# A change to a kernel

A Trainium2 kernel in Tile for eight cores. Each change is traced through the code before it is run; then its result is given, and at the end why.

## The inputs

From the reference program:

~~~python
D_MODEL = 2048
BATCH = 1
SEQ = 512
DEPTH = 1
CHUNK = 64
Q_BLOCK = 128
HEAD_DIM = 64
N_HEADS_DIFF = D_MODEL // (4 * HEAD_DIM)
N_HEADS_SB = D_MODEL // (4 * HEAD_DIM)
N_HEADS_CH = D_MODEL // (4 * HEAD_DIM)
DIFF_WIDTH = N_HEADS_DIFF * 2 * HEAD_DIM
SB_WIDTH = N_HEADS_SB * HEAD_DIM
CH_WIDTH = N_HEADS_CH * HEAD_DIM
MIX_WIDTH = DIFF_WIDTH + SB_WIDTH + CH_WIDTH
QKV_WIDTH = 3 * MIX_WIDTH
LEFT_CHUNKS = 8
BAND = (LEFT_CHUNKS + 1) * CHUNK
MAX_REL = 128
N_REL = (CHUNK - 1) + MAX_REL + 1
D_FF = 5632
CONV_WIDTH = 3
NORM_EPS = 1e-6
SUBLN_EPS = 1e-5
kernel_name = 'hybrid_chunk_causal_diff_sb_band_encoder'
_drawn_inputs = setup_float32
def setup_float32(seed: int = 0) -> dict:
    key = jax.random.key(0)
    ks = jax.random.split(key, 20)
    def nrm(k, shape, scale):
        return jax.random.normal(k, shape, jnp.float32) * scale
    def gain(k, shape):
        return 1.0 + nrm(k, shape, 0.05)
    return {
        'x': nrm(ks[0], (BATCH, SEQ, D_MODEL), 1.0),
        'attn_norm': gain(ks[1], (DEPTH, D_MODEL)),
        'w_qkv': nrm(ks[2], (DEPTH, D_MODEL, QKV_WIDTH), D_MODEL ** -0.5),
        'lambda_q1': nrm(ks[3], (DEPTH, HEAD_DIM), 0.1),
        'lambda_k1': nrm(ks[4], (DEPTH, HEAD_DIM), 0.1),
        'lambda_q2': nrm(ks[5], (DEPTH, HEAD_DIM), 0.1),
        'lambda_k2': nrm(ks[6], (DEPTH, HEAD_DIM), 0.1),
        'diff_subln': gain(ks[7], (DEPTH, 2 * HEAD_DIM)),
        'sb_norm': gain(ks[8], (DEPTH, N_HEADS_SB, HEAD_DIM)),
        'rel_bias': nrm(ks[9], (DEPTH, N_HEADS_CH, N_REL), 0.2),
        'ch_norm': gain(ks[10], (DEPTH, N_HEADS_CH, HEAD_DIM)),
        'w_o': nrm(ks[11], (DEPTH, MIX_WIDTH, D_MODEL), MIX_WIDTH ** -0.5),
        'ffn_norm': gain(ks[12], (DEPTH, D_MODEL)),
        'w_gate': nrm(ks[13], (DEPTH, D_MODEL, D_FF), D_MODEL ** -0.5),
        'w_up': nrm(ks[14], (DEPTH, D_MODEL, D_FF), D_MODEL ** -0.5),
        'conv_w': nrm(ks[15], (DEPTH, CONV_WIDTH, D_FF), CONV_WIDTH ** -0.5),
        'conv_b': nrm(ks[16], (DEPTH, D_FF), 0.02),
        'w_down': nrm(ks[17], (DEPTH, D_FF, D_MODEL), D_FF ** -0.5),
        'final_norm': gain(ks[18], (D_MODEL,)),
    }
def setup_float32(seed=0):
    import zlib
    import numpy as np
    out = dict(_drawn_inputs(seed))
    spreads = {}
    factors = {'lambda_q1': 4.379,
     'lambda_k1': 3.175,
     'lambda_q2': 64.0,
     'sb_norm': 2.939,
     'ch_norm': 2.73,
     'conv_b': 6.856,
     'diff_subln': 4.242,
     'ffn_norm': 3.115}
    for name, (base, spread) in spreads.items():
        noise = np.random.default_rng([zlib.crc32(name.encode()), seed]).standard_normal(out[name].shape)
        drawn = base * np.exp(spread * noise) if base else spread * noise
        out[name] = jnp.asarray(drawn.astype(out[name].dtype))
    for name, factor in factors.items():
        out[name] = (out[name] * factor).astype(out[name].dtype)
    return out
def setup_inputs():
    return {k: jnp.asarray(v).astype(jnp.bfloat16) for k, v in setup_float32(0).items()}
~~~

## The kernel

This version passes the check below. Parts that the changes do not touch are left out, as marked.

~~~python
import numpy as np
import concourse.bass as bass
from concourse import mybir
BF = mybir.dt.bfloat16
F32 = mybir.dt.float32
ACT = mybir.ActivationFunctionType
ALU = mybir.AluOpType
AX = mybir.AxisListType
GROUPS = [list(range(8))]
CORES = ("core_a", "core_b", "hbm")
NEG = -30000.0
def input_shard_spec():
# ... lines 13 to 25 left out
def _alibi_table():
    p = np.arange(128)[:, None]
    j = np.arange(512)[None, :]
    dist = np.abs(p - j + 384).astype(np.float32)
    tab = np.stack([-(2.0 ** (-(h + 1))) * dist for h in range(8)]).astype(np.float32)
# ... lines 31 to 36 stand in the diff
    pid = SP.partition_id()
    pid_g = PL.partition_id()
    out = outs[0][0]
    x = ins["x"][0]
    alibi_dram = nc.inline_tensor(_alibi_table(), name="alibi_table")
    relrow_dram = nc.dram_tensor("relrow_scratch", [1, 640], BF)
    SC.preload_act_table_set("natural_log_exp_and_others")
    P = tc.sbuf_pool(name="persist", bufs=1)
# ... lines 45 to 54 stand in the diff
    wd6 = pp.tile([64, 8, 256], BF, name="wd6")
    ygd = [pp.tile([128, 8, 256], BF, name=f"ygd{h}") for h in range(2)]
    ygs = [pp.tile([128, 8, 256], BF, name=f"ygs{h}") for h in range(2)]
    xg = [[pp.tile([128, 8, 256 + 4 * m], BF, name=f"xg{h}_{m}") for m in range(2)] for h in range(2)]
    x1T = pp.tile([128, 2, 512], BF, name="x1T")
    xsend = [[pp.tile([128, 256 + 4 * m], BF, name=f"xsend{h}_{m}") for m in range(2)] for h in range(2)]
    ph1_cm = tc.sbuf_pool(name="ph1", bufs=1)
    p1 = ph1_cm.__enter__()
    w1 = p1.tile([128, 16, 2, 3, 64], BF, name="w1")
    w2 = p1.tile([128, 16, 3, 128], BF, name="w2")
    wd_flat = wd[:].rearrange("p r t d -> p (r t d)")
    x0 = p1.tile([128, 2, 2048], BF, name="x0")
    xs = [x0[:], wd_flat[:, 0:4096].rearrange("p (b d) -> p b d", b=2)]
    hT = [p1.tile([128, 16, 256], BF, name=f"hT{h}") for h in range(2)]
    xcol = p1.tile([128, 4, 256], BF, name="xcol")
# ... lines 70 to 73 left out
    ident = pp.tile([128, 128], BF, name="ident")
# ... lines 75 to 79 left out
    nones = pp.tile([128, 128], BF, name="nones")
    DVE.memset(nones[:], -1.0)
    negU = pp.tile([128, 128], BF, name="negU")
    PL.affine_select(out=negU[:], in_=nones[:], pattern=[[-1, 128]], compare_op=ALU.is_ge, fill=0.0, base=0, channel_multiplier=1)
    ones_b = pp.tile([128, 128], BF, name="ones_b")
    DVE.memset(ones_b[:], 1.0)
    ones_d = pp.tile([128, 128], BF, name="ones_d")
    DVE.memset(ones_d[:], 1.0 / 128)
    ones_s = pp.tile([128, 128], BF, name="ones_s")
# ... lines 89 to 91 left out
    onec = pp.tile([128, 1], BF, name="onec")
# ... lines 93 to 95 left out
    eps6 = pp.tile([128, 1], F32, name="eps6")
    DVE.memset(eps6[:], 1e-6)
    eps5 = pp.tile([128, 1], F32, name="eps5")
# ... lines 99 to 114 left out
    SC.dma_start(out=grow[:], in_=ins["attn_norm"][0].rearrange("(k p) -> k p", p=128))
    relb = pp.tile([2, 96], BF, name="relb")
    SC.dma_start(out=relb[:], in_=ins["rel_bias"][0, 0].rearrange("(a p) -> a p", p=96))
# ... lines 118 to 124 left out
    alibi = pp.tile([128, 512], BF, name="alibi")
# ... lines 126 to 132 left out
    for i, n in enumerate(("lambda_q1", "lambda_k1", "lambda_q2", "lambda_k2")):
# ... lines 134 to 136 left out
        cv = ins["conv_w"][0, j, :] if j < 3 else ins["conv_b"][0, :]
        PL.dma_start(out=prow[6 + 5 * j:11 + 5 * j, :], in_=cv[0:640].rearrange("(t p) -> t p", p=128))
    PL.dma_start(out=prow[26:29, 0:64], in_=ins["conv_w"][0, :, 640:704])
# ... lines 140 to 146 stand in the diff
    def cw(j, t, m):
        c = 6 + 5 * j + t if t < 5 else 26 + j
        return prm[0:m, c:c + 1]
    prm = pp.tile([128, 32], F32, name="prm")
    neglam = pp.tile([128, 1], F32, name="neglam")
# ... lines 152 to 158 stand in the diff
        lam2 = pp.tile([128, 2, 64], F32, name="lam2")
        l2 = DVE.tensor_tensor(lam2[:], lamv[:, 0:4:2, :], lamv[:, 1:4:2, :], ALU.mult)
        tc.add_manual_dep(l2.ins, after2.ins.name, mybir.DependencyInfo(mybir.DependencyClass.NoSync, mybir.DependencyReason.DATA), reason="order")
        lams = pp.tile([128, 2], F32, name="lams")
        DVE.tensor_reduce(lams[:], lam2[:], AX.X, ALU.add)
        lame = pp.tile([128, 2], F32, name="lame")
        SC.activation(lame[:], lams[:], ACT.Exp)
        DVE.tensor_tensor(neglam[:], lame[:, 1:2], lame[:, 0:1], ALU.subtract)
        DVE.tensor_scalar(neglam[:], neglam[:], -0.2, None, ALU.add)
        DVE.tensor_scalar(gy_f[:, 0:1], prm[:, 2:3], 0.8, None, ALU.mult)
        DVE.tensor_copy(gy_f[:, 1:2], prm[:, 3:4])
    qbc = p1.tile([128, 2, 512], BF, name="qbc")
    qa = p1.tile([128, 2, 512], BF, name="qa")
    for q in (qbc, qa):
        DVE.memset(q[64:128, 0, :], 0.0)
        DVE.memset(q[0:64, 1, :], 0.0)
    kbc = p1.tile([128, 512], BF, name="kbc")
    ka = p1.tile([128, 512], BF, name="ka")
    vbc = p1.tile([128, 4, 2, 64], BF, name="vbc")
    va = p1.tile([128, 4, 128], BF, name="va")
# ... lines 179 to 197 stand in the diff
            SC.activation(wd_flat[:, 4096 + b * 2048:6144 + b * 2048], xs[h][:, b, :], ACT.Square, accum_out=ssq[:, b:b + 1])
# ... lines 199 to 213 stand in the diff
                lq, lk = w2[:, k, 0, :], w2[:, k, 1, :]
            st, sp = k == 0, k == 15
# ... lines 216 to 223 stand in the diff
    def qkv_evac(h, g, qk, vv):
        q, kk, v = (qbc, kbc, vbc) if g == 1 else (qa, ka, va)
        cs = slice(h * 256, h * 256 + 256)
        lo, hi = slice(0, 64), slice(64, 128)
        DVE.scalar_tensor_tensor(q[lo, 0, cs], qk[lo, 0, :], 0.125, rb2[h][lo], ALU.mult, ALU.mult)
        if g == 1:
            DVE.tensor_tensor(kk[lo, cs], qk[hi, 0, :], rb2[h][hi], ALU.mult)
            DVE.scalar_tensor_tensor(q[hi, 1, cs], qk[lo, 1, :], 0.125, rb2[h][lo], ALU.mult, ALU.mult)
            d = DVE.tensor_tensor(kk[hi, cs], qk[hi, 1, :], rb2[h][hi], ALU.mult)
        else:
            DVE.scalar_tensor_tensor(q[hi, 1, cs], qk[hi, 0, :], 0.125, rb2[h][hi], ALU.mult, ALU.mult)
            d = DVE.tensor_tensor(kk[:, cs], qk[:, 1, :], rb2[h][:], ALU.mult)
        for b in range(2):
            o = v[:, 2 * h + b]
            if g == 1:
                o = o.rearrange("p s c -> p (s c)")
# ... lines 240 to 254 stand in the diff
        DVE.memset(relrow[:], 1.0)
        DVE.tensor_copy(relrow[:, 383:575], relp[:])
        DVE.tensor_scalar(relrow[:, 0:383], relrow[:, 0:383], relrow[:, 383:384], None, ALU.mult)
        DVE.tensor_scalar(relrow[:, 575:640], relrow[:, 575:640], relrow[:, 574:575], None, ALU.mult)
        SC.dma_start(out=relrow_dram[:, :], in_=relrow[:])
        band = pp.tile([128, 512], BF, name="band")
        src = relrow_dram[0:1, 0:512]
# ... lines 262 to 327 stand in the diff
        def scores():
            for m, q in enumerate(maps):
                s, j = tiles[m]
                PE.matmul(s[:, j, :], q[:, i * 128:(i + 1) * 128], kk[:, 0:W], start=j == 0, stop=False, skip_group_check=True)
                PE.matmul(s[:, j, :], flipm[:], table[:, 384 - i * 128:512], start=False, stop=True, skip_group_check=True)
                if not joint:
                    DVE.tensor_reduce(negm[:, m:m + 1], s[:, 0, :], AX.X, ALU.max, negate=True)
            if joint:
                DVE.tensor_reduce(negm[:, 0:nm], tiles[0][0][:], AX.X, ALU.max, negate=True)
            for m in range(nm):
                s, j = tiles[m]
                SC.activation(e[:, m, :W], s[:, j, :], ACT.Exp, bias=negm[:, m:m + 1], accum_out=ls[:, m:m + 1])
            rl = p1.tile([128, 2], F32, name=name + "r", tag=name + "r", bufs=2)
            DVE.reciprocal(rl[:, 0:nm], ls[:, 0:nm])
            if nm == 2:
                DVE.tensor_tensor(rl[:, 1:2], rl[:, 1:2], neglam[:], ALU.mult)
            for m in range(nm):
                DVE.tensor_scalar(dg[:, m, :], ident[:], rl[:, m:m + 1], None, ALU.mult)
        def normalise():
            first = True
            for kb in range(i + 1):
                for m in range(nm):
                    PE.matmul(pt[:, kb * 128:(kb + 1) * 128], e[:, m, kb * 128:(kb + 1) * 128], dg[:, m, :], start=first, stop=True, skip_group_check=True)
                    first = False
            if nm == 2:
                DVE.tensor_copy(pts[:, :W], pt)
# ... lines 354 to 400 stand in the diff
        def send(dst, src, sem):
            inc = cc.remote_dma_broadcast_einops(dst[:], src[:], remote_sem=sem, repeat="R p f -> S p R f")
            cc.wait_inc(sem, inc, acquire=[dst[:]])
        class OutProj:
# ... lines 405 to 449 stand in the diff
                tc.add_manual_dep(d.ins, paced[-n].ins.name, mybir.DependencyInfo(mybir.DependencyClass.Sync, mybir.DependencyReason.DATA), reason="pace")
            paced.append(d)
        SP.dma_start(out=xcol[:], in_=x[:, bass.ds(pid * 256, 256)].rearrange("(b p) d -> p b d", p=128))
        wo_d = ins["w_o"][0]
        SP.dma_start(out=wo[:, 0:8, :], in_=wo_d[0:1024, :].rearrange("(r p) d -> p r d", p=128))
        SP.dma_start(out=wo[0:64, 8:16, :], in_=wo_d[1024:1536, :].rearrange("(r p) d -> p r d", p=64))
        SP.dma_start(out=wo[64:128, 8:16, :], in_=wo_d[1536:2048, :].rearrange("(r p) d -> p r d", p=64))
        for c in range(8):
            rows, ks = slice(c * 256, (c + 1) * 256), slice(2 * c, 2 * c + 2)
# ... lines 459 to 533 stand in the diff
    actg = [[p2.tile([128 if t < 5 else 64, 8, 256], BF, name=f"ag{h}_{t}") for t in range(6)] for h in range(2)]
    og = [p2.tile([128, 8, 258], BF, name=f"og{i}") for i in range(4)]
    with tc.collective(replica_groups=GROUPS, shared_outs=[t[:] for a in actg for t in a] + [t[:] for t in og], sems=16) as cc:
        def send2(dst, src, sem):
            inc = cc.remote_dma_broadcast_einops(dst[:], src[:], remote_sem=sem, repeat="R p f -> S p R f")
            cc.wait_inc(sem, inc, acquire=[dst[:]])
        halo = [p2.tile([128, 2], BF, name=f"halo{t}") for t in range(6)]
        def ffn_act(h, t, gu):
            m = 128 if t < 5 else 64
            g = p2.tile([128, 2, 258], BF, name="gs", tag="gs", bufs=3)
# ... lines 544 to 549 left out
            else:
                DVE.tensor_tensor(g[0:64, 0, 2:258], gu[0:64, 0, :], rb2[h][0:64], ALU.mult)
                DVE.tensor_tensor(g[0:64, 1, 2:258], gu[64:128, 0, :], rb2[h][64:128], ALU.mult)
            if h == 0:
                DVE.tensor_copy(halo[t][0:m, :], g[0:m, 0, 256:258])
            c = p2.tile([128, 256], BF, name="cs", tag="cs", bufs=3)
            DVE.tensor_scalar(c[0:m], g[0:m, 0, 2:258], cw(2, t, m), None, ALU.mult)
            DVE.scalar_tensor_tensor(c[0:m], g[0:m, 0, 1:257], cw(1, t, m), c[0:m], ALU.mult, ALU.add)
            DVE.scalar_tensor_tensor(c[0:m], g[0:m, 0, 0:256], cw(0, t, m), c[0:m], ALU.mult, ALU.add)
            s = p2.tile([128, 256], BF, name="ss", tag="ss", bufs=3)
            SC.activation(s[0:m], c[0:m], ACT.Silu, bias=cw(3, t, m))
            a = p2.tile([128, 256], BF, name="as", tag="as", bufs=6)
            DVE.tensor_tensor(a[0:m], s[0:m], g[0:m, 1, 2:258], ALU.mult)
            send2(actg[h][t], a[0:m], cc.sems[h * 6 + t])
# ... lines 564 to 570 stand in the diff
                    PE.matmul(dn[:], actg[h][t][:, r, cs], wd[:, r, t, :], start=first, stop=False)
                    first = False
            for m in range(2):
                PE.matmul(dn[:, m * 128:(m + 1) * 128], x1T[:, m, i * 128:(i + 1) * 128], ident[:], start=False, stop=False, skip_group_check=True)
            for r in range(8):
                PE.matmul(dn[:], actg[h][5][:, r, cs], wd6[:, r, :], start=False, stop=r == 7)
            os_ = p2.tile([128, 258], BF, name="os", tag="os", bufs=2)
            jk = p2.tile([128, 256], BF, name="jk", tag="jk", bufs=2)
            sf = p2.tile([128, 1], F32, name="sf", tag="sf", bufs=2)
            SC.activation(jk[:], dn[:], ACT.Square, accum_out=sf[:])
            DVE.tensor_copy(os_[:, 256:257], sf[:])
            DVE.tensor_tensor(os_[:, 257:258], sf[:], os_[:, 256:257], ALU.subtract)
            DVE.tensor_tensor(os_[:, 0:256], dn[:], gfin[:], ALU.mult)
            send2(og[i], os_, cc.sems[12 + i])
        def final_tile(i):
            st = p2.tile([128, 1], F32, name="fst", tag="fst", bufs=2)
            DVE.tensor_reduce(st[:], og[i][:, :, 256:258], AX.XY, ALU.add)
            DVE.tensor_scalar(st[:], st[:], 1.0 / 2048, 1e-6, ALU.mult, ALU.add)
            PL.tensor_tensor(st[:], st[:], nhalf[:, 0:1], ALU.pow)
            o = p2.tile([128, 8, 256], BF, name="fo", tag="fo", bufs=2)
            DVE.tensor_scalar(o[:, 0:5, :], og[i][:, 0:5, 0:256], st[:], None, ALU.mult)
            SC.activation(o[:, 5:8, :], og[i][:, 5:8, 0:256], ACT.Copy, scale=st[:])
# ... lines 593 to 603 stand in the diff
                if i:
                    final_tile(i - 1)
# ... lines 606 to 609 left out
~~~

## The check

Each version is built for the chip and then run in the instruction-level simulator with its race detector on. The run must end, and the outputs must be finite and agree with the reference within bounds. A version can fail by a data race, a semaphore race, a deadlock, NaN or inf, wrong values, a read of memory that it has not written, or a refusal by the build. The simulator fills memory that was never written with NaN and refuses most reads of bytes that still belong to an earlier tile. Tile gives a tile its slot at its first write; tiles of one tag take their slots in the order in which the code first writes them, while other ready work may be reordered; a deadlock over slots is found when the kernel is built. The race detector takes semaphore waits and drains, with what follows from them, as order. Queue order serves between TensorE's matmuls and transposes, except in the row-tile case below; on another engine it does not order a compute instruction's write after an earlier compute instruction's read, whatever the distance. It also counts as data races, when nothing orders them, two engines on one PSUM bank and 32-partition quadrant, reads included; two matmuls from different row tiles of one tiling mode into one bank and quadrant; and two Pool instructions in which different Q7 cores both read or both write the same 16 partitions, the cores being counted from each operand's start partition. A wait on an engine's compute instruction covers its earlier compute instructions. Most reads of SBUF or PSUM bytes last written under another tensor's name are refused, padding included.

## Change 1, to the kernel above

~~~diff
--- before.py
+++ after.py
@@ -31,6 +31,45 @@
     mask = (j - 384) // 64 > p // 64
     tab = np.where(mask[None], np.float32(NEG), tab)
     return tab.reshape(8 * 128, 512)
+def interleave(chains, banks):
+    now, free, events = 0.0, banks, {}
+    live = [[g, 0.0, next(g)] for g in chains]
+    while live:
+        moved = True
+        while moved:
+            moved = False
+            for c in list(live):
+                while c[2] is not None and c[2][0] != "burst":
+                    kind, arg = c[2][0], c[2][1]
+                    if kind == "wait":
+                        if arg not in events:
+                            break
+                        c[1] = max(c[1], events[arg])
+                    elif kind == "take":
+                        if free < arg:
+                            break
+                        free -= arg
+                        c[1] = max(c[1], now)
+                    elif kind == "give":
+                        free += arg
+                    elif kind == "set":
+                        events[arg] = c[1] + c[2][2]
+                    elif kind == "lat":
+                        c[1] += arg
+                    c[2] = next(c[0], None)
+                    moved = True
+                if c[2] is None:
+                    live.remove(c)
+        ready = [c for c in live if c[2][0] == "burst"]
+        if not ready:
+            assert not live, [c[2] for c in live]
+            break
+        c = next((c for c in ready if c[1] <= now), None) or min(ready, key=lambda c: c[1])
+        now = max(now, c[1]) + c[2][1]
+        c[1] = now
+        c[2] = next(c[0], None)
+        if c[2] is None:
+            live.remove(c)
 def kernel(tc, ins, outs):
     nc = tc.nc
     PE, DVE, SC, PL, SP = nc.tensor, nc.vector, nc.scalar, nc.gpsimd, nc.sync
@@ -45,10 +84,8 @@
     pp = P.__enter__()
     psA_cm = tc.psum_pool(name="ps", bufs=1)
     ps = psA_cm.__enter__()
-    def bankA(shape, dt=F32, name="pa"):
-        return ps.tile(shape, dt, tag="A", bufs=3, name=name)
-    def bankG(shape, dt=F32, name="pg"):
-        return ps.tile(shape, dt, tag="G", bufs=4, name=name)
+    def bank(shape, dt=F32, name="pb"):
+        return ps.tile(shape, dt, tag="bank", bufs=8, name=name)
     wo = pp.tile([128, 16, 256], BF, name="wo")
     wgu = pp.tile([128, 16, 1408], BF, name="wgu")
     wd = pp.tile([128, 8, 5, 256], BF, name="wd")
@@ -140,7 +177,7 @@
     PL.dma_start(out=prow[29:30, 0:64], in_=ins["conv_b"][0:1, 640:704])
     gfin = pp.tile([128, 256], BF, name="gfin")
     PL.dma_start(out=gfin[:], in_=ins["final_norm"].rearrange("(o d) -> o d", o=1).broadcast_to([128, 256]))
-    gcol_p = bankG([128, 16], BF, name="gcol_p")
+    gcol_p = bank([128, 16], BF, name="gcol_p")
     PE.transpose(gcol_p[:], grow[:], ident[0:16, 0:16])
     gcol_f = pp.tile([128, 16], F32, name="gcol_f")
     DVE.tensor_copy(gcol_f[:], gcol_p[:])
@@ -152,7 +189,7 @@
     gy_f = pp.tile([128, 2], F32, name="gy_f")
     gffn_f = prm[:, 4:6]
     def parameters(after, after2):
-        prm_p = bankG([128, 32], BF, name="prm_p")
+        prm_p = bank([128, 32], BF, name="prm_p")
         tp_ = PE.transpose(prm_p[:, 0:31], prow[:], ident[0:31, 0:31])
         tc.add_manual_dep(tp_.ins, after.ins.name, mybir.DependencyInfo(mybir.DependencyClass.NoSync, mybir.DependencyReason.DATA), reason="order")
         DVE.tensor_copy(prm[:, 0:31], prm_p[:, 0:31])
@@ -179,19 +216,21 @@
     rb2 = [pp.tile([128, 256], F32, name=f"rb{h}") for h in range(2)]
     rst = [p1.tile([128, 2], F32, name=f"rst{h}") for h in range(2)]
     def broadcast_rows(pool, r, dst):
-        rh = pool.tile([128, 2], BF, name="rh", tag="rh", bufs=1)
+        rh = pool.tile([128, 2], BF, name="rh", tag="rh", bufs=2)
         DVE.tensor_copy(rh[:], r[:])
-        parts = pool.tile([128, 2, 2], F32, name="rpt", tag="rpt", bufs=1)
+        parts = pool.tile([128, 2, 2], F32, name="rpt", tag="rpt", bufs=2)
         DVE.tensor_copy(parts[:, 0, :], rh[:])
         DVE.tensor_tensor(parts[:, 1, :], r[:], rh[:], ALU.subtract)
         dg = pool.tile([128, 2, 2, 128], BF, name="dgr", tag="dgr", bufs=1)
         for l in range(2):
             for b in range(2):
                 DVE.tensor_scalar(dg[:, l, b, :], ident[:], parts[:, l, b:b + 1], None, ALU.mult)
-        rp = bankG([128, 256], name="rp")
-        for l in range(2):
-            PE.matmul(rp[:], ones_b[:], dg[:, l].rearrange("p b c -> p (b c)"), start=l == 0, stop=l == 1)
-        DVE.tensor_copy(dst[:], rp[:])
+        def finish():
+            rp = bank([128, 256], name="rp")
+            for l in range(2):
+                PE.matmul(rp[:], ones_b[:], dg[:, l].rearrange("p b c -> p (b c)"), start=l == 0, stop=l == 1)
+            DVE.tensor_copy(dst[:], rp[:])
+        return finish
     def rms_x(h):
         ssq = p1.tile([128, 2], F32, name=f"ssq{h}")
         for b in range(2):
@@ -199,15 +238,14 @@
         lg = p1.tile([128, 2], F32, name=f"lg{h}")
         SC.activation(lg[:], ssq[:], ACT.Ln, scale=1.0 / 2048, bias=eps6[:])
         SC.activation(rst[h][:], lg[:], ACT.Exp, scale=-0.5)
-        broadcast_rows(p1, rst[h], rb2[h])
     def transpose_chunk(h, c):
-        tp = bankG([128, 4, 256], BF, name="tp")
+        tp = bank([128, 4, 256], BF, name="tp")
         for j in range(4):
             for b in range(2):
                 PE.transpose(tp[:, j, b * 128:(b + 1) * 128], xs[h][:, b, (4 * c + j) * 128:(4 * c + j + 1) * 128], ident[:])
         DVE.tensor_tensor(hT[h][:, 4 * c:4 * c + 4, :], tp[:], gcol_f[:, 4 * c:4 * c + 4].unsqueeze(2).broadcast_to([128, 4, 256]), ALU.mult)
-    def qk_chunk(h, g, c, qk):
-        for k in range(4 * c, 4 * c + 4):
+    def qk_steps(h, g, ks, qk):
+        for k in ks:
             if g == 1:
                 lq, lk = (w1[:, k, t, 0:2].rearrange("p s c -> p (s c)") for t in range(2))
             else:
@@ -216,8 +254,8 @@
             PE.matmul(qk[:, 0, :], lq, hT[h][:, k, :], start=st, stop=sp, skip_group_check=True)
             last = PE.matmul(qk[:, 1, :], lk, hT[h][:, k, :], start=False, stop=sp, skip_group_check=True)
         return last
-    def v_chunk(h, g, c, vv):
-        for k in range(4 * c, 4 * c + 4):
+    def v_steps(h, g, ks, vv):
+        for k in ks:
             rv = w1[:, k, :, 2, :] if g == 1 else w2[:, k, 2, :]
             for b in range(2):
                 PE.matmul(vv[:, 2 * h + b, :], hT[h][:, k, b * 128:(b + 1) * 128], rv, start=k == 0 and b == 0 and h == 0, stop=k == 15, skip_group_check=True)
@@ -240,15 +278,15 @@
             SC.activation(o, vv[:, 2 * h + b, :], ACT.Copy, scale=rst[h][:, b:b + 1])
         return d
     def qkv_tiles():
-        return bankA([128, 2, 256], name="qk")
+        return bank([128, 2, 256], name="qk")
     def v_tile():
-        return bankA([128, 4, 128], name="vv")
+        return bank([128, 4, 128], name="vv")
     def band_table():
         relc = pp.tile([96, 2], BF, name="relc")
-        relc_p = bankG([96, 2], BF, name="relc_p")
+        relc_p = bank([96, 2], BF, name="relc_p")
         PE.transpose(relc_p[:], relb[:], ident[0:2, 0:2])
         DVE.tensor_copy(relc[:], relc_p[:])
-        relp = bankG([1, 192], name="relp")
+        relp = bank([1, 192], name="relp")
         PE.matmul(relp[:, 0:96], relc[:, 1:2], anti96[:], start=True, stop=True)
         PE.matmul(relp[:, 96:192], relc[:, 0:1], anti96[:], start=False, stop=True, skip_group_check=True)
         relrow = pp.tile([1, 640], BF, name="relrow")
@@ -262,66 +300,70 @@
         SC.dma_start(out=band[:], in_=bass.AP(src.tensor, src.offset, [[1, 128], [1, 512]]))
         PL.memset(band[64:128, 448:512], NEG)
         return band
+    def pv(oT, rows, cols, lhs, rhs, first):
+        PE.matmul(oT[rows, 0, cols], lhs, rhs, start=first, stop=True, skip_group_check=True)
     def stick_breaking(h, oT):
         blocks = [(0, 256), (1, 128)] if h == 0 else [(0, 256), (1, 256), (2, 256), (3, 128)]
         tiles = [blocks[i:i + 2] for i in range(0, len(blocks), 2)]
         where = {}
-        zs, sps = [], []
-        for ti, bl in enumerate(tiles):
-            W = sum(w for _, w in bl)
-            z = bankG([128, W], name="z")
-            off = 0
-            for i, (kb, w) in enumerate(bl):
-                PE.matmul(z[:, off:off + w], kbc[:, kb * 128:(kb + 1) * 128], qbc[:, 0, h * 256 + 256 - w:h * 256 + 256], start=i == 0, stop=True, skip_group_check=True)
-                where[kb] = (ti, off, w)
-                off += w
-            zs.append(z)
-        for ti, bl in enumerate(tiles):
-            W = sum(w for _, w in bl)
-            e = p1.tile([128, 512], F32, name="sbe", tag="sbe", bufs=2)
-            DVE.tensor_scalar(e[:, :W], zs[ti][:], 40.0, None, ALU.min)
-            SC.activation(e[:, :W], e[:, :W], ACT.Exp)
-            SC.activation(e[:, :W], e[:, :W], ACT.Ln, bias=1.0)
-            sp = p1.tile([128, 512], BF, name="sbsp", tag="sbsp", bufs=2)
-            DVE.tensor_tensor(sp[:, :W], zs[ti][:], e[:, :W], ALU.max)
-            sps.append(sp)
+        zs, sps, aas = [], [], []
         def diag_off(kb):
             return where[kb][1] + (128 if kb == 2 * h + 1 and where[kb][2] == 256 else 0)
         def mask(t, kb):
             d = t[:, diag_off(kb):diag_off(kb) + 128]
             PL.affine_select(out=d, in_=d, pattern=[[1, 128]], compare_op=ALU.is_gt, fill=0.0, base=0, channel_multiplier=-1)
-        for kb in (2 * h, 2 * h + 1):
-            mask(sps[where[kb][0]], kb)
-        for kb, w in blocks:
-            ti, off, _ = where[kb]
-            PE.matmul(zs[ti][:, off:off + w], negU[:], sps[ti][:, off:off + w], start=False, stop=True, skip_group_check=True)
-            for kb2, w2_ in blocks[kb + 1:]:
-                t2, o2, _ = where[kb2]
-                PE.matmul(zs[ti][:, off + w - w2_:off + w], nones[:], sps[t2][:, o2:o2 + w2_], start=False, stop=True, skip_group_check=True)
-        aas = []
-        for ti, bl in enumerate(tiles):
-            W = sum(w for _, w in bl)
-            a = p1.tile([128, 512], BF, name="sba", tag="sba", bufs=2)
-            SC.activation(a[:, :W], zs[ti][:], ACT.Exp)
-            aas.append(a)
-        for kb in (2 * h, 2 * h + 1):
-            mask(aas[where[kb][0]], kb)
-        for n, (kb, w) in enumerate(blocks):
-            ti, off, _ = where[kb]
-            PE.matmul(oT[0:64, 256 - w:256], vbc[:, kb, 0, :], aas[ti][:, off:off + w], start=n == 0, stop=n == len(blocks) - 1, skip_group_check=True)
-    def softmax_block(i, maps, table, flipm, kk, name, bank=bankG):
+        def scores():
+            for ti, bl in enumerate(tiles):
+                W = sum(w for _, w in bl)
+                z = bank([128, W], name="z")
+                off = 0
+                for i, (kb, w) in enumerate(bl):
+                    PE.matmul(z[:, off:off + w], kbc[:, kb * 128:(kb + 1) * 128], qbc[:, 0, h * 256 + 256 - w:h * 256 + 256], start=i == 0, stop=True, skip_group_check=True)
+                    where[kb] = (ti, off, w)
+                    off += w
+                zs.append(z)
+            for ti, bl in enumerate(tiles):
+                W = sum(w for _, w in bl)
+                e = p1.tile([128, 512], F32, name="sbe", tag="sbe", bufs=2)
+                DVE.tensor_scalar(e[:, :W], zs[ti][:], 40.0, None, ALU.min)
+                SC.activation(e[:, :W], e[:, :W], ACT.Exp)
+                SC.activation(e[:, :W], e[:, :W], ACT.Ln, bias=1.0)
+                sp = p1.tile([128, 512], BF, name="sbsp", tag="sbsp", bufs=2)
+                DVE.tensor_tensor(sp[:, :W], zs[ti][:], e[:, :W], ALU.max)
+                sps.append(sp)
+            for kb in (2 * h, 2 * h + 1):
+                mask(sps[where[kb][0]], kb)
+        def suffix():
+            for kb, w in blocks:
+                ti, off, _ = where[kb]
+                PE.matmul(zs[ti][:, off:off + w], negU[:], sps[ti][:, off:off + w], start=False, stop=True, skip_group_check=True)
+                for kb2, w2_ in blocks[kb + 1:]:
+                    t2, o2, _ = where[kb2]
+                    PE.matmul(zs[ti][:, off + w - w2_:off + w], nones[:], sps[t2][:, o2:o2 + w2_], start=False, stop=True, skip_group_check=True)
+            for ti, bl in enumerate(tiles):
+                W = sum(w for _, w in bl)
+                a = p1.tile([128, 512], BF, name="sba", tag="sba", bufs=2)
+                SC.activation(a[:, :W], zs[ti][:], ACT.Exp)
+                aas.append(a)
+            for kb in (2 * h, 2 * h + 1):
+                mask(aas[where[kb][0]], kb)
+        def values():
+            for n, (kb, w) in enumerate(blocks):
+                ti, off, _ = where[kb]
+                pv(oT, slice(0, 64), slice(256 - w, 256), vbc[:, kb, 0, :], aas[ti][:, off:off + w], n == 0)
+        return scores, suffix, values
+    def softmax_block(i, maps, table, flipm, kk, name):
         W = (i + 1) * 128
         nm = len(maps)
         negm = p1.tile([128, 2], F32, name=name + "m", tag=name + "m", bufs=2)
         ls = p1.tile([128, 2], F32, name=name + "l", tag=name + "l", bufs=2)
         e = p1.tile([128, nm, 512], BF, name=name + "e", tag=name + "e", bufs=2)
         joint = nm * W <= 512
-        banks = bank if isinstance(bank, (list, tuple)) else [bank] * nm
         if joint:
-            s = banks[0]([128, nm, W], name="s")
+            s = bank([128, nm, W], name="s")
             tiles = [(s, m) for m in range(nm)]
         else:
-            tiles = [(banks[m]([128, 1, W], name="s"), 0) for m in range(nm)]
+            tiles = [(bank([128, 1, W], name="s"), 0) for m in range(nm)]
         pt = tiles[0][0][:].rearrange("p m w -> p (m w)")[:, 0:W]
         dg = p1.tile([128, 2, 128], BF, name=name + "d", tag=name + "d", bufs=2)
         pts = p1.tile([128, 512], BF, name=name + "p", tag=name + "p", bufs=2)
@@ -354,47 +396,52 @@
             else:
                 SC.activation(pts[:, :W], pt, ACT.Copy)
         return scores, normalise, pts
-    def band_attention(h, oT):
-        for i in (2 * h, 2 * h + 1):
+    def attention_block(i, oT, started, diff):
+        if diff:
+            scores, normalise, pts = softmax_block(i, [qa[:, 0, :], qa[:, 1, :]], alibi, ident, ka, "a")
+        else:
             scores, normalise, pts = softmax_block(i, [qbc[:, 1, :]], band, anti, kbc, "c")
-            scores()
-            normalise()
-            o = (i % 2) * 128
+        def values():
+            cols = slice((i % 2) * 128, (i % 2) * 128 + 128)
             for kb in range(i + 1):
-                PE.matmul(oT[64:128, o:o + 128], vbc[:, kb, 1, :], pts[:, kb * 128:(kb + 1) * 128], start=kb == 0 and i % 2 == 0, stop=kb == i, skip_group_check=True)
-    def diff_block(i, oT, bank):
-        scores, normalise, pts = softmax_block(i, [qa[:, 0, :], qa[:, 1, :]], alibi, ident, ka, "a", bank)
-        def values():
-            o = (i % 2) * 128
-            for kb in range(i + 1):
-                PE.matmul(oT[:, o:o + 128], va[:, kb, :], pts[:, kb * 128:(kb + 1) * 128], start=kb == 0 and i % 2 == 0, stop=kb == i, skip_group_check=True)
+                w = pts[:, kb * 128:(kb + 1) * 128]
+                if diff:
+                    pv(oT, slice(0, 128), cols, va[:, kb, :], w, not started)
+                else:
+                    pv(oT, slice(64, 128), cols, vbc[:, kb, 1, :], w, not started)
+                started.append(1)
         return scores, normalise, values
     def head_norm(oT, ones, eps, g, ysend):
         sq = p1.tile([128, 256], BF, name="sq", tag="sq", bufs=2)
-        SC.activation(sq[:], oT[:], ACT.Square)
-        ss = bankG([128, 256], name="ss")
-        PE.matmul(ss[:], ones[:], sq[:], start=True, stop=True)
-        r = p1.tile([128, 256], F32, name="rr", tag="rr", bufs=1)
-        SC.activation(r[:], ss[:], ACT.Ln, bias=eps[:])
-        SC.activation(r[:], r[:], ACT.Exp, scale=-0.5)
-        DVE.scalar_tensor_tensor(ysend[:], oT[:], g, r[:], ALU.mult, ALU.mult)
+        SC.activation(sq[:], oT[:, 0, :], ACT.Square)
+        def finish():
+            ss = oT[:, 1, :]
+            PE.matmul(ss, ones[:], sq[:], start=False, stop=True, skip_group_check=True)
+            r = p1.tile([128, 256], F32, name="rr", tag="rr", bufs=1)
+            SC.activation(r[:], ss, ACT.Ln, bias=eps[:])
+            SC.activation(r[:], r[:], ACT.Exp, scale=-0.5)
+            DVE.scalar_tensor_tensor(ysend[:], oT[:, 0, :], g, r[:], ALU.mult, ALU.mult)
+        return finish
     korder = list(range(0, 16, 2)) + list(range(1, 16, 2))
-    def ffn_matmul(h, t):
-        gu = bankA([128, 2, 256], name="gu")
-        for n, k in enumerate(korder):
+    def ffn_steps(h, t, gu, ns):
+        for n in ns:
+            k = korder[n]
             xk = xg[h][k % 2][:, k // 2, 0:256]
             if t < 5:
                 for i in range(2):
                     PE.matmul(gu[:, i, :], wgu[:, k, i * 768 + t * 128:i * 768 + (t + 1) * 128], xk, start=n == 0 and i == 0, stop=n == 15, skip_group_check=True)
             else:
                 PE.matmul(gu[:, 0, :], wgu[:, k, 640:768], xk, start=n == 0, stop=n == 15)
+    def ffn_matmul(h, t):
+        gu = bank([128, 2, 256], name="gu")
+        ffn_steps(h, t, gu, range(16))
         return gu
     def rms_x1(h, pool):
         st = pool.tile([128, 2], F32, name="st", tag="st", bufs=2)
         DVE.tensor_reduce(st[:], xg[h][1][:, :, 256:260].rearrange("p r (l b) -> p b r l", b=2), AX.XY, ALU.add)
         DVE.tensor_scalar(st[:], st[:], 1.0 / 2048, 1e-6, ALU.mult, ALU.add)
         PL.tensor_tensor(st[:], st[:], nhalf[:], ALU.pow)
-        broadcast_rows(pool, st, rb2[h])
+        return broadcast_rows(pool, st, rb2[h])
     ys_d = [p1.tile([128, 256], BF, name=f"ysd{h}") for h in range(2)]
     ys_s = [p1.tile([128, 256], BF, name=f"yss{h}") for h in range(2)]
     with tc.collective(replica_groups=GROUPS, shared_outs=[t[:] for t in ygd + ygs + xg[0] + xg[1]], sems=8) as cc:
@@ -405,45 +452,50 @@
             def __init__(self, h):
                 self.h = h
                 self.sq = p1.tile([128, 2, 256], BF, name="sqx", tag="sqx", bufs=1)
-                self.xo = [bankG([128, 256], name="xo") for _ in range(2)]
+                self.xo = [bank([128, 2, 256], name="xo") for _ in range(2)]
             def residual(self, m):
                 for b in range(2):
-                    PE.matmul(self.xo[m][:, b * 128:(b + 1) * 128], xcol[:, 2 * self.h + b, m * 128:(m + 1) * 128], ident[:], start=b == 0, stop=False, skip_group_check=True)
-            def heads(self, m, diff):
+                    PE.matmul(self.xo[m][:, 0, b * 128:(b + 1) * 128], xcol[:, 2 * self.h + b, m * 128:(m + 1) * 128], ident[:], start=b == 0, stop=False, skip_group_check=True)
+            def heads(self, m, diff, rs):
                 src, base = (ygd, 0) if diff else (ygs, 8)
-                for r in range(8):
-                    PE.matmul(self.xo[m][:], wo[:, base + r, m * 128:(m + 1) * 128], src[self.h][:, r, :], start=False, stop=diff and r == 7, skip_group_check=True)
+                for r in rs:
+                    PE.matmul(self.xo[m][:, 0, :], wo[:, base + r, m * 128:(m + 1) * 128], src[self.h][:, r, :], start=False, stop=diff and r == 7, skip_group_check=True)
             def done(self, m):
-                h, xo = self.h, self.xo[m]
-                DVE.tensor_scalar(xsend[h][m][:, 0:256], xo[:], gffn_f[:, m:m + 1], None, ALU.mult)
+                h, xo = self.h, self.xo[m][:, 0, :]
+                DVE.tensor_scalar(xsend[h][m][:, 0:256], xo, gffn_f[:, m:m + 1], None, ALU.mult)
                 if m == 0:
                     send(xg[h][0], xsend[h][0], cc.sems[4 + 2 * h])
-                SC.activation(self.sq[:, m, :], xo[:], ACT.Square)
-                SC.activation(x1T[:, m, h * 256:h * 256 + 256], xo[:], ACT.Copy)
+                SC.activation(self.sq[:, m, :], xo, ACT.Square)
+                SC.activation(x1T[:, m, h * 256:h * 256 + 256], xo, ACT.Copy)
             def sumsq(self):
                 h = self.h
-                s1 = bankG([128, 2], name="s1")
+                s1 = self.xo[0][:, 1, 0:2]
                 for m in range(2):
                     for b in range(2):
-                        PE.matmul(s1[:, b:b + 1], self.sq[:, m, b * 128:(b + 1) * 128], onec[:], start=b == 0 and m == 0, stop=m == 1, skip_group_check=True)
-                DVE.tensor_copy(xsend[h][1][:, 256:258], s1[:])
-                DVE.tensor_tensor(xsend[h][1][:, 258:260], s1[:], xsend[h][1][:, 256:258], ALU.subtract)
+                        PE.matmul(s1[:, b:b + 1], self.sq[:, m, b * 128:(b + 1) * 128], onec[:], start=False, stop=m == 1, skip_group_check=True)
+                DVE.tensor_copy(xsend[h][1][:, 256:258], s1)
+                DVE.tensor_tensor(xsend[h][1][:, 258:260], s1, xsend[h][1][:, 256:258], ALU.subtract)
                 send(xg[h][1], xsend[h][1], cc.sems[5 + 2 * h])
         qk1, qk3, vv1 = qkv_tiles(), qkv_tiles(), v_tile()
-        transpose_chunk(0, 0)
-        transpose_chunk(1, 0)
-        band = band_table()
-        for c in range(1, 4):
-            transpose_chunk(0, c)
-            transpose_chunk(1, c)
-        rms_x(0)
-        rms_x(1)
-        for c in range(4):
-            qk_chunk(0, 1, c, qk1)
-            last = qk_chunk(1, 1, c, qk3)
-            v_chunk(0, 1, c, vv1)
-            v_chunk(1, 1, c, vv1)
-        qkv_evac(0, 1, qk1, vv1)
+        with tc.manual_schedule(engines={mybir.EngineType.PE, mybir.EngineType.DVE}):
+            transpose_chunk(0, 0)
+            transpose_chunk(1, 0)
+            band = band_table()
+            for c in range(1, 4):
+                transpose_chunk(0, c)
+                transpose_chunk(1, c)
+            rms_x(0)
+            rms_x(1)
+            for c in range(4):
+                ks = range(4 * c, 4 * c + 4)
+                qk_steps(0, 1, ks, qk1)
+                last = qk_steps(1, 1, ks, qk3)
+                v_steps(0, 1, ks, vv1)
+                v_steps(1, 1, ks, vv1)
+            for f in [broadcast_rows(p1, rst[h], rb2[h]) for h in range(2)]:
+                f()
+            qkv_evac(0, 1, qk1, vv1)
+            parameters(last, qkv_evac(1, 1, qk3, vv1))
         paced = []
         def pace(d, n=3):
             if len(paced) >= n:
@@ -459,75 +511,136 @@
             pace(SP.dma_start(out=wgu[:, ks, 0:704], in_=ins["w_gate"][0, rows, :].rearrange("(k p) f -> p k f", p=128)))
             pace(SP.dma_start(out=wgu[:, ks, 768:1408], in_=ins["w_up"][0, rows, 0:640].rearrange("(k p) f -> p k f", p=128)))
             pace(SP.dma_start(out=wgu[:, ks, 704:768], in_=ins["w_up"][0, rows, 640:704].rearrange("(k p) f -> p k f", p=128)))
-        oTd = [None, None]
-        oTs = [None, None]
-        def attention_sc(h):
-            oTs[h] = bankG([128, 256], name="oTs")
-            stick_breaking(h, oTs[h])
-            band_attention(h, oTs[h])
-            head_norm(oTs[h], ones_s, eps6, gy_f[:, 1:2], ys_s[h])
-            send(ygs[h], ys_s[h], cc.sems[2 * h])
-        def attention_d(h):
-            oTd[h] = ps.tile([128, 256], F32, tag="T", bufs=1, name="oTd")
-            for i in (2 * h, 2 * h + 1):
-                for step in diff_block(i, oTd[h], bankA):
-                    step()
-            head_norm(oTd[h], ones_d, eps5, gy_f[:, 0:1], ys_d[h])
-            send(ygd[h], ys_d[h], cc.sems[2 * h + 1])
-        parameters(last, qkv_evac(1, 1, qk3, vv1))
-        attention_sc(0)
         wdd = ins["w_down"][0].rearrange("(r f) d -> r f d", r=8)
         for r in range(8):
             pace(SP.dma_start(out=wd[:, r], in_=wdd[r, 0:640, :].rearrange("(t p) d -> p t d", p=128)))
         pace(SP.dma_start(out=wd6[:], in_=wdd[:, 640:704, :].rearrange("r p d -> p r d")))
-        attention_sc(1)
-        qk2, vv2 = qkv_tiles(), v_tile()
-        for c in range(4):
-            qk_chunk(0, 2, c, qk2)
-        for c in range(4):
-            v_chunk(0, 2, c, vv2)
-        qkv_evac(0, 2, qk2, vv2)
-        attention_d(0)
-        qk4 = qkv_tiles()
-        for c in range(4):
-            qk_chunk(1, 2, c, qk4)
-            v_chunk(1, 2, c, vv2)
-        qkv_evac(1, 2, qk4, vv2)
+        oTs, oTd, gus = {}, {}, {}
+        starts = {("s", 0): [], ("s", 1): [], ("d", 0): [], ("d", 1): []}
+        def sb_chain(h):
+            nz = h + 1
+            yield "take", nz + 1
+            oTs[h] = bank([128, 2, 256], name="oTs")
+            scores, suffix, values = stick_breaking(h, oTs[h])
+            yield "set", f"oTs{h}", 0.0
+            yield "burst", 0.2 * nz
+            scores()
+            yield "lat", 3.2 + 0.8 * nz
+            yield "burst", 0.4 * nz
+            suffix()
+            yield "lat", 1.2 + 0.6 * nz
+            yield "burst", 0.3 * nz
+            values()
+            yield "give", nz
+            yield "set", f"sb{h}", 0.0
+        def softmax_chain(i, diff):
+            h = i // 2
+            nb = 2 if diff and i >= 2 else 1
+            yield "wait", f"qa{h}" if diff else f"oTs{h}"
+            if diff and i % 2:
+                yield "wait", f"oTd{h}"
+            yield "take", nb + (diff and i % 2 == 0)
+            if diff and i % 2 == 0:
+                oTd[h] = bank([128, 2, 256], name="oTd")
+                yield "set", f"oTd{h}", 0.0
+            oT = oTd[h] if diff else oTs[h]
+            scores, normalise, values = attention_block(i, oT, starts["d" if diff else "s", h], diff)
+            yield "burst", (0.14 * (i + 1)) * (1 + diff)
+            scores()
+            yield "lat", 1.9 + 0.2 * i + diff * (0.6 + 0.3 * i)
+            yield "burst", 0.066 * (i + 1) * (1 + diff)
+            normalise()
+            yield "lat", 0.7 + 0.1 * i
+            yield "burst", 0.066 * (i + 1)
+            values()
+            yield "give", nb
+            yield "set", f"{'d' if diff else 'c'}{i}", 0.0
+        def norm_chain(h, diff):
+            for e in ([f"d{2 * h}", f"d{2 * h + 1}"] if diff else [f"sb{h}", f"c{2 * h}", f"c{2 * h + 1}"]):
+                yield "wait", e
+            if diff:
+                f = head_norm(oTd[h], ones_d, eps5, gy_f[:, 0:1], ys_d[h])
+            else:
+                f = head_norm(oTs[h], ones_s, eps6, gy_f[:, 1:2], ys_s[h])
+            yield "lat", 0.9
+            yield "burst", 0.14
+            f()
+            if diff:
+                send(ygd[h], ys_d[h], cc.sems[2 * h + 1])
+            else:
+                send(ygs[h], ys_s[h], cc.sems[2 * h])
+            yield "set", f"yg{'d' if diff else 's'}{h}", 5.2
+            yield "lat", 1.8
+            yield "give", 1
+        vshared = {}
+        def qkv_chain(h):
+            if h == 0:
+                yield "take", 2
+                vshared[0] = v_tile()
+            else:
+                yield "wait", "qkv0"
+                yield "take", 1
+            qk, vv = qkv_tiles(), vshared[0]
+            for k in range(16):
+                yield "burst", 0.4
+                qk_steps(h, 2, [k], qk)
+                v_steps(h, 2, [k], vv)
+            qkv_evac(h, 2, qk, vv)
+            yield "set", f"qkv{h}", 0.0
+            yield "set", f"qa{h}", 1.6
+            yield "lat", 1.6
+            yield "give", 1 + h
+        def out_chain(h):
+            if h:
+                yield "wait", "x1T0"
+            yield "wait", f"ygs{h}"
+            yield "take", 2
+            o = OutProj(h)
+            for m in range(2):
+                yield "burst", 0.14
+                o.residual(m)
+                for j in range(2):
+                    yield "burst", 0.53
+                    o.heads(m, False, range(4 * j, 4 * j + 4))
+            yield "wait", f"ygd{h}"
+            for m in range(2):
+                for j in range(2):
+                    yield "burst", 0.53
+                    o.heads(m, True, range(4 * j, 4 * j + 4))
+                o.done(m)
+                if m == 0:
+                    yield "set", f"x{h}_0", 4.2
+            yield "set", f"x1T{h}", 0.0
+            yield "lat", 1.2
+            yield "burst", 0.06
+            o.sumsq()
+            yield "set", f"x{h}_1", 4.2
+            yield "lat", 0.5
+            yield "give", 2
+        def ffn_chain(t):
+            yield "wait", "x0_0"
+            yield "take", 1
+            gus[t] = bank([128, 2, 256], name="gu")
+            for n in range(16):
+                if n == 8:
+                    yield "wait", "x0_1"
+                yield "burst", 0.27
+                ffn_steps(0, t, gus[t], [n])
+        def rms_chain():
+            yield "wait", "x0_1"
+            yield "take", 1
+            f = rms_x1(0, p1)
+            yield "lat", 2.8
+            yield "burst", 0.27
+            f()
+            yield "give", 1
+        chains = [norm_chain(0, False), norm_chain(0, True), norm_chain(1, False), norm_chain(1, True), rms_chain(),
+                  sb_chain(0), softmax_chain(0, False), softmax_chain(1, False), sb_chain(1),
+                  softmax_chain(0, True), softmax_chain(1, True), softmax_chain(2, True), softmax_chain(3, True),
+                  softmax_chain(2, False), softmax_chain(3, False),
+                  qkv_chain(0), qkv_chain(1), out_chain(0), out_chain(1), ffn_chain(0), ffn_chain(1)]
         with tc.manual_schedule(engines={mybir.EngineType.PE}):
-            oTd[1] = ps.tile([128, 256], F32, tag="T", bufs=1, name="oTd")
-            o0 = OutProj(0)
-            for m in range(2):
-                o0.residual(m)
-            o0.heads(0, False)
-            sc2, nm2, vl2 = diff_block(2, oTd[1], [bankA, bankA])
-            sc3, nm3, vl3 = diff_block(3, oTd[1], [bankA, bankG])
-            sc2()
-            sc3()
-            o0.heads(1, False)
-            nm2()
-            o0.heads(0, True)
-            o0.done(0)
-            vl2()
-            nm3()
-            o0.heads(1, True)
-            o0.done(1)
-            vl3()
-            o0.sumsq()
-            o1 = OutProj(1)
-            for m in range(2):
-                o1.residual(m)
-            o1.heads(0, False)
-            head_norm(oTd[1], ones_d, eps5, gy_f[:, 0:1], ys_d[1])
-            send(ygd[1], ys_d[1], cc.sems[3])
-            o1.heads(1, False)
-            gus = [ffn_matmul(0, 0)]
-            rms_x1(0, p1)
-            o1.heads(0, True)
-            o1.done(0)
-            o1.heads(1, True)
-            o1.done(1)
-            gus.append(ffn_matmul(0, 1))
-            o1.sumsq()
+            interleave(chains, 8)
     ph1_cm.__exit__(None, None, None)
     ph2_cm = tc.sbuf_pool(name="ph2", bufs=1, reuse_waits="tile")
     p2 = ph2_cm.__enter__()
@@ -564,7 +677,7 @@
         def down_tile(i):
             h, b = i // 2, i % 2
             cs = slice(b * 128, b * 128 + 128)
-            dn = bankA([128, 256], name="dn")
+            dn = bank([128, 256], name="dn")
             first = True
             for t in range(5):
                 for r in range(8):
@@ -593,11 +706,14 @@
             SP.dma_start(out=out[i * 128:(i + 1) * 128, :], in_=o[:].rearrange("p r d -> p (r d)"))
         with tc.manual_schedule():
             tiles = [(h, t) for h in range(2) for t in range(6)]
+            gus = [gus[0], gus[1]]
             for n, ht in enumerate(tiles):
+                if n == 2:
+                    finish_rms = rms_x1(1, p2)
+                if n == 3:
+                    finish_rms()
                 if n + 2 < len(tiles):
                     gus.append(ffn_matmul(*tiles[n + 2]))
-                if n == 2:
-                    rms_x1(1, p2)
                 ffn_act(*ht, gus[n])
             for i in range(4):
                 down_tile(i)
~~~

### Trace

1. Hunks, in order.
- `interleave` is added: a build-time model with a clock, 8 banks and named events.
- `bankA`, `bankG` and tag T become one tag `bank`, bufs=8.
- `gcol_p` and `prm_p` are renamed onto it.
- `broadcast_rows` is split into a DVE part and `finish()`; rh and rpt get bufs=2, dgr stays at 1.
- `rms_x` no longer broadcasts; the qk/v chunks become steps.
- Stick-breaking, band attention and head norm are split into stages; oT becomes [128,2,256], with ss in its second half.
- OutProj puts `s1` in `xo[0][:, 1, 0:2]`.
- A manual schedule over PE and DVE covers the first phase, and `parameters` moves into it.
- The w_down loads come earlier, and chains replace the hand-ordered PE block.
- Phase 2 uses `bank`, and its `rms_x1` is split over n=2 and n=3.

2. dgr. `for f in [broadcast_rows(p1, rst[h], rb2[h]) for h in range(2)]` builds both DVE parts before either finish, with one dgr slot. Does the second dg wait on something behind it? DVE order: dg(0) writes, rh and parts of h=1, dg(1) writes, copy to rb2[0], copy to rb2[1]. PE order: rp0 matmuls, rp1 matmuls. dg(1) needs rp0 finished; rp0 needs only dg(0) and a bank. qk1, qk3 and vv1 hold 3 banks, so one is free. The rb2[0] copy stands after dg(1), but neither rp0 nor rp1 needs it (rp1 takes another bank). With each engine in its own order there is no cycle. How `manual_schedule` orders the two engines against each other is not printed.

3. First-phase banks. First writes run gcol_p, tp, tp, relc_p, relp, six tp, qk1, qk3, vv1, rp0, rp1, prm_p. Each tp is released by the DVE product that follows in the same order. relc_p's copy feeds relp on PE, and DVE reaches that copy after only two tp evacuations. `parameters(last, qkv_evac(...))` evaluates the evacuation first, so both NoSync edges point forward.

4. Can `interleave` hit its assert? At now=0 with free=8: sb0 takes 2 (6 left), sm0F 1 (5), sm1F 1 (4), sb1 takes 3 (1), sm2F 1 (0). sm3F and qkv0 stay blocked. `1+False` is 1. When sm0F gives its bank, sm3F takes it; the next gives let qkv0 take 2. After qa0, sm0T takes 2 and sm1T 1. sm1T and sm3T wait for oTd, so they cannot overtake the even block. Late worst case: out0 2 + out1 2 + ffn 2 leaves 2, and sm2T wants 3; out0 by then needs nothing from sm2T and gives 2. With out1 2 and ffn 2 held, 4 are free: sm2T takes 3, gives 2, then sm3T fits. Everything drains.

5. Do gives match the accesses? sb gives nz after `values`, and oTs is given by its norm chain after `f()`. Softmax gives nb likewise. qkv0 gives qk2 and qkv1 gives qk4 plus vv. Both gu banks are kept for phase 2. So at any first write, all banks beyond 8 have their whole access list earlier in the code.

6. SBUF tags with two slots, clock run by hand. Bursts: sb0 to 0.2, sm0F to 0.34, sm1F to 0.62, sb1 to 1.02, sm2F to 1.44. Then sm0F normalises at 2.24, sm1F at 2.72, sm0F values at about 3.0, sm3F scores at 3.07, sm2F normalises after 3.74. The third `ce` waits for normalise 0, which comes earlier on PE than normalise 2. pts of block 2 waits for values 0, also earlier. Stick-breaking: suffix0 at about 4.2, suffix1 after 5.8, values0 about 6.4, values1 about 9. sp2 waits for suffix0 and a2 for values0; both precede their PE readers. No cycle.

7. Written bits in oT. Is `PE.matmul(ss, ..., start=False)` adding to stale data? The Trainium skill's PSUM page says a first matmul clears bits of the whole 2 KiB bank over the quadrants it writes. Stick-breaking's first pv clears quadrants 0-1, the first band pv clears 2-3 via `not started`, and a diff first pv clears all four. Only one start occurs per bank and quadrant, because stick-breaking starts only at `n == 0` and for the band and diff blocks `started.append(1)` follows the first. Columns 256-511 are therefore clear and ss overwrites. The second block's columns are clear too, so whichever order blocks run in is right.

8. `s1`: the residual's `start=b == 0` cleared xo[0]'s bank; columns 256 and 257 are untouched until sumsq. m=0 overwrites, m=1 adds. Correct values.

9. Bank conflicts. In `finish`, ss waits for sq, hence for the Square read; Ln reads ss, and DVE reads `oT[:, 0, :]` only with r, produced after Ln. xo is read by DVE and ScalarE inside one tile, a same-bank pair that Tile orders. sumsq writes xo[0] behind those reads by the same tracking. pv operands use all 128 rows, so no two row tiles meet. DVE operations carry one PSUM tensor each.

10. Events against data. `heads` waits for ygs/ygd, set after the send is recorded. ffn step n=8 is k=1, the first from `xg[0][1]`, after `x0_1`. rb2[0] is rewritten only after `x0_1`, which lies behind qkv0's evacuation; rb2[1] is rewritten in phase 2, after qkv1. Semaphore indices are unchanged.

11. sqx, one slot: out1's Square waits for sumsq0. x1T0 is set before sumsq0, but sumsq0 precedes sumsq1, and the heads between them need no sqx. It closes.

12. Phase 2: `gus = [gus[0], gus[1]]` turns the dict into a list; finish at n=3 precedes the first use of rb2[1] at n=6. `dn` takes a freed bank. Space grows by one rh and one rpt slot per pool, small; the total cannot be formed from the printed lines.

13. Weighing: no certain fault. The riskiest new access is the start=False ss (and s1) sharing a bank with live sums, closed by the single start per bank and quadrant, `first`/`not started`. Left over are the single dgr slot under two-engine manual order and tight SBUF. The expected result is a pass.

Verdict before the run: it passes the check (chance of passing: 77 in 100).

### Result

The version passed the check.

## Why change 1 passed

A near version read memory that it had not written, or went out of bounds:

~~~text
concourse.bass_interp.WorkerFailure: Worker process crashed during simulation: 1 (exit code 1), 3 (exit code 1), 4 (exit code 1), 5 (exit code 1), 7 (exit code 1), 8 (exit code 1)
Worker 1 raised RuntimeError: Attempt to read data for sbuf tensor xg0_1_114 (id: 15) accessed memory that's uninitialized
(The other workers' errors are in this exception's `raised`, and on stderr.)
~~~

From that version to this one:

~~~diff
--- before.py
+++ after.py
@@ -609,9 +609,11 @@
                     o.heads(m, True, range(4 * j, 4 * j + 4))
                 o.done(m)
-                yield "set", f"x{h}_{m}", 4.2 + 1.2 * m
+                if m == 0:
+                    yield "set", f"x{h}_0", 4.2
             yield "set", f"x1T{h}", 0.0
             yield "lat", 1.2
             yield "burst", 0.06
             o.sumsq()
+            yield "set", f"x{h}_1", 4.2
             yield "lat", 0.5
             yield "give", 2
~~~

The easiest place to break is the event that admits readers of `xg[0][1]`. `send` declares the arrival with `cc.wait_inc(sem, inc, acquire=[dst[:]])`. By the tools' settled rule this executes nothing: of the reads and writes of `dst`, only those that the core records later wait for the count. `interleave` runs a waiting chain's Python up to its next burst once its event is set and the banks it takes are free, so an event set before the send lets a reader be recorded with no wait.

`o.sumsq()` holds `send(xg[h][1], xsend[h][1], cc.sems[5 + 2 * h])`, and here `yield "set", f"x{h}_1", 4.2` follows it. `x0_0` is sound too, because `done(0)` sends before that event is set.

The near version set `x{h}_{m}` right after `o.done(m)`. With m=1, `out_chain(0)` then stopped at `yield "burst", 0.06` with `sumsq` still unrun, while the waits of `rms_chain` and of the `ffn_chain`s at n=8 were already met. The extra `1.2 * m` moved only the model's clock, which orders bursts and does not hold back code that runs before a chain's next burst. The message names `xg0_1` as uninitialized. The reader is likely `DVE.tensor_reduce(st[:], xg[h][1][:, :, 256:260]...` in `rms_x1`, recorded without a burst; the message does not say which instruction.

On a chip. No chip run of this version is shown, and a pass in the simulator leaves that open.

The trace in hindsight. Step 10 came closest: it placed "the first from `xg[0][1]`" after `x0_1`, and said that ygs/ygd are set after their send is recorded. It never checked that `x0_1` itself follows the send in `sumsq`, nor the `rms_x1` read of the same tile, and that order decides the case. Step 13 named the start=False ss and s1 as riskiest instead. The recounts hold: bursts ending at 0.2, 0.34, 0.62, 1.02 and 1.44, `korder[8]` equal to 1, and bank takes of 2, 1, 1, 3 and 1. The pass settles the doubts over the single dgr slot and SBUF space. Step 12 itself said that the space total could not be formed.

To carry over. When build-time generators decide the recording order, check that each event admitting readers of a remotely written buffer is set after the code that records the send and its `cc.wait_inc`. A later modelled time does not replace that order.
